# A change to a kernel

A Trainium2 kernel in Tile. Each change is traced through the code before it is run; then its result is given, and at the end why.

## The inputs

From the reference program:

~~~python
D_MODEL = 1024
BATCH = 1
SEQ = 512
DEPTH = 1
GRID_W = 64
WIN_H_MAX = 8
WIN_W = 16
ATTN_HEADS = 8
ATTN_HEAD_DIM = 64
ATTN_WIDTH = ATTN_HEADS * ATTN_HEAD_DIM
DN_HEADS = 4
DN_HEAD_DIM = 128
DN_WIDTH = DN_HEADS * DN_HEAD_DIM
DN_CONV = 5
DN_CHUNK = 64
D_MIX = ATTN_WIDTH + DN_WIDTH
IN_COLS = 3 * ATTN_WIDTH + 4 * DN_WIDTH + 4 * DN_HEADS
N_GROUPS = 8
EXPERTS_PER_GROUP = 8
N_EXPERTS = N_GROUPS * EXPERTS_PER_GROUP
TOP_K_IN_GROUP = 2
D_EXPERT = D_MODEL // 4
MOE_BLOCK = 256
EPS = 1e-6
ML_HEADS = 4
ML_HEAD_DIM = 256
ML_W = ML_HEADS * ML_HEAD_DIM
ML_CHUNK = 64
SC_W = D_MODEL
CONV_K = 3
SB_HEADS = 16
SB_HEAD_DIM = 64
SB_W = SB_HEADS * SB_HEAD_DIM
SB_BLOCK = 128
N_BRANCH = 3
D_FF = 4 * D_MODEL
SPLIT_SIZES = (ML_W, ML_W, ML_W, ML_W, ML_HEADS, ML_HEADS,
               SC_W, SC_W, SC_W,
               SB_W, SB_W, SB_W,
               D_MODEL, D_MODEL, D_MODEL)
N_IN = sum(SPLIT_SIZES)
_drawn_inputs = setup_inputs
def setup_inputs(seed=0):
    out = dict(first_inputs(seed))
    for name, value in second_inputs(seed + 1).items():
        if name != "x":
            out[name + "_2"] = value
    return out
def setup_inputs(seed=0):
    import zlib
    import numpy as np
    out = dict(_drawn_inputs(seed))
    spreads = {}
    factors = {'ln1_g': 2.751,
     'attn_q_norm_g': 3.846,
     'attn_k_norm_g': 4.367,
     'attn_out_norm_g': 11.996,
     'dn_out_norm_g': 5.118,
     'ln2_g': 3.954,
     'router_group_b': 6.877,
     'router_expert_b': 4.398,
     'ml_norm_g_2': 149.328,
     'norm_mlp_g_2': 10.296,
     'norm_final_g_2': 23.435,
     'conv_w_2': 2.881,
     'w_sc_proj_2': 2.892,
     'w_sb_proj_2': 4.328}
    for name, (base, spread) in spreads.items():
        noise = np.random.default_rng([zlib.crc32(name.encode()), seed]).standard_normal(out[name].shape)
        drawn = base * np.exp(spread * noise) if base else spread * noise
        out[name] = __import__('jax').numpy.asarray(drawn.astype(out[name].dtype))
    for name, factor in factors.items():
        out[name] = (out[name] * factor).astype(out[name].dtype)
    return out
~~~

## The kernel

This version passes the check below. Parts that the changes do not touch are left out, as marked.

~~~python
import math
from collections import deque
from contextlib import ExitStack
from itertools import chain
import concourse.bass as bass
import concourse.tile as tile
from concourse import mybir
from concourse._compat import with_exitstack
F32 = mybir.dt.float32
F32R = mybir.dt.float32r
BF16 = mybir.dt.bfloat16
I32 = mybir.dt.int32
U32 = mybir.dt.uint32
AF = mybir.ActivationFunctionType
OP = mybir.AluOpType
AX = mybir.AxisListType
PSUM = bass.MemoryType.PSUM
SEQ = 512
D = 1024
EPS = 1e-6
NEG = -1.0e30
def drain(g):
    for _ in g:
        pass
def together(*gens):
    live = list(gens)
    while live:
        live = [g for g in live if next(g, g) is not g]
def pad(dense, g):
# ... lines 30 to 34 left out
    drain(dense)
def merge(*gens):
    live = [[0.0, i, g, w] for i, (g, w) in enumerate(gens)]
# ... lines 38 to 50 left out
class Parts:
    def __init__(self, hi, lo):
        self.hl = (hi, lo)
    def __getitem__(self, i):
        p, a, k, t = i
        return self.hl[a][p, k, t]
class Kern:
    def __init__(self, ctx, tc, A, out, dbg):
        self.ctx, self.tc, self.nc, self.A, self.out, self.dbg = ctx, tc, tc.nc, A, out, dbg
        nc = tc.nc
        self.TE, self.VE, self.SE, self.GE, self.SY = nc.tensor, nc.vector, nc.scalar, nc.gpsimd, nc.sync
        self.flip = 0
        self.pstag = "ps"
        self.specs, self.sptr = [], 0
        self.loaded = {"job": deque(), "moe": deque(), "sum": deque()}
# ... lines 66 to 72 stand in the diff
            self.GE.dma_start(self.dbg[name], ap)
    def copy(self, o, i, eng=None):
        if eng is None:
# ... lines 76 to 79 left out
        elif eng == "g":
            self.GE.tensor_copy(o, i)
        else:
            self.SE.copy(o, i)
    def bcast_rows(self, src, n):
        return bass.AP(tensor=src.tensor, offset=src.offset, ap=[[0, 128], [1, n]])
    def add_load(self, ring, fn, kind="job"):
        self.specs.append((ring, fn, kind))
# ... lines 88 to 94 stand in the diff
            t = self.ring_pool[ring].tile([128, 2048], F32, name="raw" + ring, tag=dict(H="hl", O="ob").get(ring, "raw" + ring))
            fn(t)
            self.loaded[kind].append((ring, t))
    def get(self, kind="job"):
        if not self.loaded[kind]:
            self.prefetch()
        return self.loaded[kind].popleft()
    def release(self, ring):
        self.free[ring] += 1
        self.prefetch()
    def ld_fm(self, src, c0, w=256):
# ... lines 106 to 108 left out
        self.add_load("A", f)
# ... lines 110 to 114 left out
    def add_job(self, view, kind, mm, last, parts=None):
# ... lines 116 to 122 left out
    def presplit(self, upto):
        while self.jsplit < min(upto, self.jlimit):
            j = self.jobs[self.jsplit]
            if j[3] != "second":
                self.cur_raw = self.get()
            ring, raw = self.cur_raw
            src = j[0](raw)
            if j[1] == "fm":
                hl = self.hlp.tile([128, 2, 8, 128], F32R, name="hl_fm", tag="hl")
            elif j[1] == "whole":
                hi, lo = hl = j[5]()
            elif j[1] == "tm":
                hl = self.hlp.tile([128, 2, 2, 512], F32R, name="hl_tm", tag="hl")
            else:
                hl = self.hlp.tile([128, 2, 8, 128], F32R, name="hl_nr", tag="hl")
            if j[1] == "nr":
                self.VE.tensor_copy(hl, self.zeros[:, None, None, :].to_broadcast([128, 2, 8, 128]))
                for (o, s) in src:
                    n = s.shape[2]
                    self.VE.tensor_copy(hl[:, 0, :, o:o + n], s)
                    self.VE.tensor_sub(hl[:, 1, :, o:o + n], s, hl[:, 0, :, o:o + n].bitcast(F32))
            else:
                if j[1] != "whole":
                    hi, lo = hl[:, 0], hl[:, 1]
                self.split(src, hi, lo)
            j[4] = hl
            if j[3] != "first":
                self.release(ring)
            self.jsplit += 1
    def run_jobs(self, n, look=2):
        for _ in range(n):
            self.presplit(self.jptr + 1 + look)
            j = self.jobs[self.jptr]
            self.jptr += 1
            yield from j[2](j[4])
            j[4] = None
# ... lines 159 to 162 left out
        ps = [pool.tile([128, 512], F32, name="acc", tag=tag) for _ in range(n)]
# ... lines 164 to 179 left out
    def tail(self):
        for look in (3, 5, 5, 5, 5, 2):
            yield from self.run_jobs(1, look)
# ... lines 183 to 192 left out
    def catch_up(self, all=True):
# ... lines 194 to 197 left out
        ps = self.pacc.tile([128, 512], F32, name="acc", tag=self.atag)
# ... lines 199 to 223 left out
    def tm(self, src, c0, evac, hsrc, rows=1024, r0=0, k0=0, close=True):
        st = {}
        nu = rows // 512
        for u in range(nu):
            self.ld_tm(src, r0 + u * 512, c0)
            for m in range(2):
                def view(raw, m=m):
                    return raw.rearrange("p (k c) -> p k c", k=4)[:, 2 * m:2 * m + 2, :]
                def mm(hl, u=u, m=m):
                    h = hsrc()
                    first, last = (u == 0 and m == 0), (u == nu - 1 and m == 1)
                    if first:
                        st["ps"] = [self.pacc.tile([128, 512], F32, name="acc", tag=self.atag)
                                    for _ in range(4)]
# ... lines 238 to 282 left out
        nc, A = self.nc, self.A
        cp = self.cp
        jp = tp.tile([128, 128], F32, name="jp")
        self.GE.iota(jp, pattern=[[1, 128]], base=0, channel_multiplier=-1,
                     allow_small_or_imprecise_dtypes=True)
        jq = tp.tile([128, 128], F32, name="jq")
        self.GE.iota(jq, pattern=[[1, 128]], base=-127, channel_multiplier=1,
                     allow_small_or_imprecise_dtypes=True)
# ... lines 291 to 329 left out
        ps = self.psm.tile([128, 128], F32, name="pvr", tag="ps")
# ... lines 331 to 336 left out
    def gain(self, pool, name, src):
        t = pool.tile([128, 1024], F32, name=name)
        self.SY.dma_start(t, self.bcast_rows(src, 1024))
        return t
    def rstd(self, pool, ss, n, scale, tag, bufs=1):
        t = pool.tile([128, n], F32, name="rs_" + tag, tag="rs_" + tag, bufs=bufs)
        self.VE.tensor_scalar(t, ss, scale, EPS, op0=OP.mult, op1=OP.add)
        self.GE.tensor_tensor(t, t, self.mhalf[:, :n], op=OP.pow)
        return t
    def norm_T(self, xsrc, gain, hl, pool, c0=0, c1=4, bufs=2):
        for c in range(c0, c1):
            drain(self.norm_block(xsrc(c), c, gain, hl, pool, bufs))
    def norm_block(self, x, c, gain, hl, pool, bufs=2):
# ... lines 350 to 352 left out
        rs = self.rstd(pool, ss, 1, 1.0 / D, "n", 4)
# ... lines 354 to 368 left out
    def front(self):
        tc, A = self.tc, self.A
# ... lines 371 to 377 left out
        dram = self.ctx.enter_context(tc.tile_pool(name="dram", bufs=1, space=bass.MemoryType.DRAM))
        self.yd = dram.tile([1024, 1024], F32, name="yd")
        self.hd = dram.tile([512, 1024], F32, name="hd")
# ... lines 381 to 401 left out
        self.tm(A["w_out"], 0, lambda c, ps: self.ev_out(c, 0, ps), lambda: self.yT)
        self.tm_whole(A["w_out"], 512, lambda c, ps: self.ev_out(c, 1, ps), lambda: self.yT,
                      lambda: Parts(fr.tile([128, 8, 512], F32R, name="whole0", tag="u1"),
# ... lines 405 to 414 stand in the diff
            self.SY.dma_start(row, A["ln1_g"].rearrange("(a b) -> a b", a=1))
            xs = []
            for c in range(4):
                xt = s0.tile([128, 1024], F32, name="x_in%d" % c)
                src = bass.AP(tensor=x.tensor, offset=x.offset + c * 16 * D, ap=[[64 * D, 8], [D, 16], [1, D]])
                (self.SE if c % 2 else self.SY).dma_start(xt, src)
                xs.append(xt)
            self.prefetch()
            self.consts(s0)
            g1 = [self.pacc.tile([128, 512], F32, name="g1", tag=self.atag) for _ in range(2)]
# ... lines 425 to 433 left out
        with tc.tile_pool(name="s1", bufs=1, reuse_waits="tile") as self.s1:
            drain(self.run_jobs(7))
# ... lines 436 to 440 left out
            drain(self.run_jobs(15))
            drain(prep)
            drain(self.run_jobs(4))
# ... lines 444 to 469 left out
        self.dump("yd", self.yTd.bitcast(F32).rearrange("p a k t -> p (a k t)"))
# ... lines 471 to 474 left out
        self.x1 = self.X1.__enter__().tile([128, 4, 1024], F32, name="x1")
        for c in range(4):
# ... lines 477 to 482 stand in the diff
        self.ring_pool["C"] = self.RC.__enter__()
        self.ring_pool["O"] = self.kp
        self.free["C"], self.free["O"] = 4, 1
        self.prefetch()
# ... lines 487 to 499 stand in the diff
        s = slice(nh * 512, nh * 512 + 512)
        self.VE.tensor_add(self.x1[:, c, s], ps, self.x1[:, c, s])
# ... lines 502 to 507 left out
    def ev_conv(self, j, ps):
        VE, SE = self.VE, self.SE
        raw = self.t2("cv_raw")
        VE.memset(raw[:, 0:2], 0.0)
        VE.memset(raw[:, 514:516], 0.0)
        SE.copy(self.perm(raw[:, 2:514]), ps.rearrange("p (b r i) -> p b r i", b=4, r=8))
# ... lines 514 to 523 left out
        self.SE.activation(th, ps, AF.Tanh, scale=0.5)
        self.VE.scalar_tensor_tensor(th, th, 1.0, ps, op0=OP.add, op1=OP.mult)
# ... lines 526 to 538 left out
    def na_bias(self):
        VE = self.VE
        with self.tc.tile_pool(name="nb", bufs=1, reuse_waits="tile") as nb:
# ... lines 542 to 569 left out
    def headnorm(self, ps, dst):
        s1, VE, SE = self.s1, self.VE, self.SE
# ... lines 572 to 576 left out
        VE.tensor_reduce(ss, v(sq), axis=AX.X, op=OP.add)
        rs = self.rstd(s1, ss, 8, 1.0 / 64, "hn", 2)
# ... lines 579 to 617 left out
        TE, VE, SE, na = self.TE, self.VE, self.SE, self.na
# ... lines 619 to 662 left out
    def na_out(self, cb, po, sm):
        TE, VE, SE, na = self.TE, self.VE, self.SE, self.na
        rc = na.tile([128, 8], F32, name="na_rc", tag="na_rc", bufs=2)
        VE.reciprocal(rc, sm)
        at = na.tile([128, 512], F32, name="na_at", tag="na_at", bufs=1)
# ... lines 668 to 671 left out
        SE.activation(sq, at, AF.Square, accum_out=ss)
        rs = self.rstd(na, ss, 1, 1.0 / 512, "na")
        VE.tensor_scalar(at, at, rs, None, op0=OP.mult)
        py = self.psm.tile([128, 4, 128], F32, name="na_py", tag="ps")
# ... lines 676 to 680 left out
    def dn_prep(self):
        TE, VE, SE, GE, dt, cs_, A = self.TE, self.VE, self.SE, self.GE, self.s1, self.cs, self.A
        tab = self.dtab
        names = ("g", "lbeta", "gc", "gtot", "rowA", "rowQ", "colB", "beta", "s1", "s2", "ks", "eg")
        T = self.T = {n: tab[:, i, :] for i, n in enumerate(names)}
# ... lines 686 to 698 left out
        VE.scalar_tensor_tensor(xx, xx, 0.0, xa, op0=OP.max, op1=OP.add)
# ... lines 700 to 748 left out
        self.GE.affine_select(dd, dd, pattern=[[0, 4], [sg, 128]], channel_multiplier=-sg, base=0,
                              compare_op=OP.is_gt if strict else OP.is_ge, fill=-1000.0)
        self.SE.activation(dd, dd, AF.Exp)
    def dn_tri(self):
        TE, VE, dt, cs_ = self.TE, self.VE, self.s1, self.cs
# ... lines 754 to 757 left out
        for c in range(4):
# ... lines 759 to 764 left out
            for d in range(2):
# ... lines 766 to 772 left out
                us = slice(u0, u0 + 4)
# ... lines 774 to 786 left out
    def dn_inv(self):
        TE, VE, SE, GE, dt = self.TE, self.VE, self.SE, self.GE, self.cs
        DG = dt.tile([128, 32, 32], F32, name="DG")
        VE.transpose(DG.rearrange("p a b -> p (a b)"), self.DGi.rearrange("p a b -> p (a b)"))
        X = dt.tile([128, 32, 32], F32, name="Xs")
# ... lines 792 to 803 left out
        P = u2[:, 3072:4096].rearrange("p (a b) -> p a b", a=32)
# ... lines 805 to 811 left out
        F, B = slice(0, 16), slice(16, 32)
# ... lines 813 to 825 left out
        def banks(name, n, a):
            t = [self.psm.tile([128, a, 512 // a], F32, name=name, tag="ps") for _ in range(min(n, 3))]
            if n == 4:
                t.append(self.psm.tile([128, a, 512 // a], F32, name=name, tag="nao", bufs=1))
            return t
        for us in (F, B):
# ... lines 832 to 841 left out
        for us in (F, B):
# ... lines 843 to 858 left out
        for half in range(2):
            us = slice(8 * half, 8 * half + 8)
# ... lines 861 to 868 left out
        for half in range(2):
            us = slice(8 * half, 8 * half + 8)
# ... lines 871 to 886 left out
    def dn_scan(self):
        TE, VE, SE, GE, ds, T = self.TE, self.VE, self.SE, self.GE, self.ds, self.T
# ... lines 889 to 896 left out
        us = lambda s, d: d * 16 + chunks[s][d] * 4
# ... lines 898 to 971 left out
    def dn_q(self, s, d, S, oacc, done, us, cols, chunks, bc):
        TE, VE, T = self.TE, self.VE, self.T
# ... lines 974 to 983 left out
    def dn_out(self, c, o):
        TE, VE, SE, ds = self.TE, self.VE, self.SE, self.ds
# ... lines 986 to 988 left out
        VE.tensor_reduce(ss, sq, axis=AX.X, op=OP.add)
        rs = self.rstd(ds, ss, 4, 1.0 / 128, "do")
# ... lines 991 to 1005 left out
                          else src.rearrange("o (p j) c -> p (o j c)", j=2))
    def moe_loads(self):
# ... lines 1008 to 1015 stand in the diff
            if left == 14:
                for c in range(4):
# ... lines 1018 to 1025 stand in the diff
        TE, VE, SE, GE, A, tc = self.TE, self.VE, self.SE, self.GE, self.A, self.tc
        self.rankE = mo.tile([128, 4, 64], F32, name="rankE")
        self.E = mo.tile([128, 2, 4, 64], F32, name="E")
# ... lines 1029 to 1032 left out
        self.more = mo.tile([128, 1], I32, name="more")
        self.slots = mo.tile([128, 2, 32], F32, name="slots")
        self.dest = mo.tile([128, 32], U32, name="dest")
# ... lines 1036 to 1038 left out
        self.G = {1: mo.tile([128, 1024], F32, name="G1")}
        GE.memset(self.G[1], 0.0)
        self.i512 = mo.tile([128, 512], F32, name="i512")
        GE.iota(self.i512, pattern=[[1, 512]], base=0, channel_multiplier=0, allow_small_or_imprecise_dtypes=True)
# ... lines 1043 to 1050 left out
        gtb = rt.tile([128, 128], BF16, name="gtb")
        VE.tensor_copy(gtb, self.ge)
        oneb = rt.tile([128, 1], BF16, name="oneb")
# ... lines 1054 to 1056 left out
        GE.iota(val, pattern=[[512, 2], [128, 4]], base=-1024, channel_multiplier=1, allow_small_or_imprecise_dtypes=True)
        lg = rt.tile([128, 4, 72], F32, name="lg")
        mx = mo.tile([128, 4, 8], F32, name="mx")
        ix = rt.tile([128, 4, 8], U32, name="ix")
        m2 = mo.tile([128, 4, 8], F32, name="m2")
# ... lines 1062 to 1068 stand in the diff
        i8 = rt.tile([128, 8], F32, name="i8")
        GE.iota(i8, pattern=[[8, 8]], base=0, channel_multiplier=0, allow_small_or_imprecise_dtypes=True)
        E = self.E
        pc = self.pacc.tile([128, 5, 64], F32, name="r_cum", tag=self.atag)
        rss = rt.tile([128, 4], F32, name="r_ss")
        rs = rt.tile([128, 4], F32, name="rs_r")
        hT = {}
        def length(c):
            sq = self.kp.tile([128, 1024], BF16, name="r_sq", tag="to", bufs=2)
            SE.activation(sq, self.x1[:, c, :], AF.Square, accum_out=rss[:, c:c + 1])
            VE.tensor_scalar(rs[:, c:c + 1], rss[:, c:c + 1], 1.0 / D, EPS, op0=OP.mult, op1=OP.add)
            GE.tensor_tensor(rs[:, c:c + 1], rs[:, c:c + 1], self.mhalf[:, 0:1], op=OP.pow)
# ... lines 1081 to 1092 left out
        def choose(c, pl):
            VE.scalar_tensor_tensor(lg[:, c, :], pl, rs[:, c:c + 1], rb, op0=OP.mult, op1=OP.add)
            yield
            VE.max(mx[:, c, :], lg[:, c, 0:8])
            yield
            VE.max_index(ix[:, c, :], mx[:, c, :], lg[:, c, 0:8])
            yield
            VE.tensor_scalar(gs[:, c:c + 1], ix[:, c, 0:1], 8.0, None, op0=OP.mult)
# ... lines 1101 to 1110 stand in the diff
            VE.max_index(i2[:, c, :], m2[:, c, :], ing[:, c, :])
            yield
            VE.tensor_scalar(ef[:, c, :], i2[:, c, 0:2], gs[:, c:c + 1], None, op0=OP.add)
# ... lines 1114 to 1117 left out
            VE.tensor_tensor(Eb[:, c], E[:, 0, c], E[:, 1, c], op=OP.add)
            yield
        hh = {}
        def high(c):
            hh[c] = rt.tile([128, 8, 128], F32, name="hh", tag="hh", bufs=2)
            x = self.x1[:, c, :].rearrange("t (p k) -> t k p", k=8)
            SE.activation(hh[c], x, AF.Copy, scale=rs[:, c:c + 1])
            SE.dma_start(self.hd[c * 128:(c + 1) * 128, :], hh[c].rearrange("t k p -> t (k p)"))
        def count(c):
# ... lines 1127 to 1131 left out
                    TE.matmul(pc[:, 4, :], oneb, Eb[:, cc, :], start=(cc == 0), stop=(cc == 3))
            VE.tensor_tensor(self.rankE[:, c], pc[:, c, :], Eb[:, c], op=OP.mult)
            VE.tensor_tensor(oh0[:, c], self.iota1[:, None, :].to_broadcast([128, 2, 64]),
# ... lines 1135 to 1141 stand in the diff
                             self.rk[:, :, c, None].to_broadcast([128, 2, 64]), op=OP.is_equal)
            VE.tensor_tensor(self.Ev[:, :, c, 0], E[:, :, c], val[:, :, c, None].to_broadcast([128, 2, 64]), op=OP.mult)
            if c == 3:
                self.lists(0)
                self.fetch(1)
                VE.tensor_copy(self.cnt, pc[:, 4, :])
                GE.tensor_copy(self.lg8, lg[:, :, 0:8])
        oh0 = mo.tile([128, 4, 2, 64], F32, name="oneh0")
        self.g0 = []
        def first(c):
            if c == 0:
                self.g0 += [self.psm.tile([128, 4, 128], F32, name="g_ps", tag=t, **k)
                            for t, k in (("nao", dict(bufs=1)), ("ps", {}))]
# ... lines 1155 to 1157 left out
        def route(c):
            if c < 3:
                length(c)
                def look():
                    pl = logits(c)
                    drain(choose(c, pl))
# ... lines 1164 to 1176 left out
            drain(choose(3, pl))
# ... lines 1178 to 1182 left out
    def places(self, pool, kp):
        VE, SE = self.VE, self.SE
        st = pool.tile([128, 8], F32, name="st")
        VE.tensor_reduce(st[:, 7:8], self.cnt, axis=AX.X, op=OP.max)
        VE.tensor_scalar(st[:, 0:7], self.iota1[:, 0:7], 64.0, None, op0=OP.mult)
        VE.tensor_tensor(st[:, 0:7], st[:, 0:7], st[:, 7:8].to_broadcast([128, 7]), op=OP.is_lt)
        VE.tensor_reduce(st[:, 7:8], st[:, 0:7], axis=AX.X, op=OP.add)
        VE.tensor_copy(self.more, st[:, 7:8])
        mx, m2 = self.mx, self.m2
        g3 = pool.tile([128, 3, 4], F32, name="g3")
        gp, e1, dn = (g3[:, i, :] for i in range(3))
        ge = self.lg8
        VE.tensor_tensor(ge, ge, mx[:, :, 0:1].to_broadcast([128, 4, 8]), op=OP.subtract)
        SE.activation(ge, ge, AF.Exp)
        VE.tensor_reduce(gp, ge, axis=AX.X, op=OP.add)
        VE.reciprocal(gp, gp)
        VE.tensor_sub(e1, m2[:, :, 1], m2[:, :, 0])
        SE.activation(e1, e1, AF.Exp)
        VE.tensor_scalar(dn, e1, 1.0, None, op0=OP.add)
        VE.reciprocal(dn, dn)
        VE.tensor_mul(self.gates[:, 0, :], gp, dn)
        VE.tensor_mul(self.gates[:, 1, :], self.gates[:, 0, :], e1)
# ... lines 1205 to 1211 stand in the diff
        for n in range(8):
            k, c = divmod(n, 4)
            for o in range(2):
                self.TE.matmul(ps[64 * o:64 * o + 64], self.R[:, k, c, :], self.Ev[:, k, c, i, o::2],
                               start=(n == 0), stop=(n == 7))
        if i:
            VE.tensor_copy(self.slots[:, 1], ps)
            return
        d = self.d32
        VE.tensor_scalar(d, ps, 1024.0, None, op0=OP.add)
        VE.tensor_scalar(self.slots[:, 0], d, 512.0, -512.0, op0=OP.is_ge, op1=OP.mult)
        VE.tensor_add(self.slots[:, 0], self.slots[:, 0], d)
        VE.tensor_copy(self.tok, self.slots[:, 0])
        VE.tensor_copy(self.dest, d)
    def fetch(self, p, ix=None):
        self.GE.indirect_dma_start(
            out=self.G[p % 2][:, :], out_offset=None, in_=self.hd[:, :],
            in_offset=bass.IndirectOffsetOnAxis(ap=self.tok[:, p:p + 1] if ix is None else ix, axis=0),
            bounds_check=511, oob_is_err=False)
    def turned(self, pool, g):
        xt = pool.tile([128, 8, 128], F32, name="XT", tag="XT", bufs=2)
        for b in range(2):
            ps = self.psm.tile([128, 4, 128], F32, name="g_ps", tag="ps")
            for k in range(4):
                self.TE.transpose(ps[:, k, :], g[:, (4 * b + k) * 128:(4 * b + k + 1) * 128], self.ident)
            self.gathered(xt, ps, b)
        return xt
# ... lines 1239 to 1241 left out
    def gate_up(self, pool, xt, w):
        TE, VE, SE = self.TE, self.VE, self.SE
        pg = self.psm.tile([128, 512], F32, name="gu", tag="ps")
        for m, k, e in [(m, k, e) for m in range(2) for k in range(8) for e in range(2)]:
            if m and not k and not e:
                yield
            TE.matmul(pg[64 * e:64 * e + 64, m * 256:(m + 1) * 256], xt[:, k, 64 * e:64 * e + 64],
                      w[2 * m + e][:, k * 256:(k + 1) * 256], start=(m == 0 and k == 0),
                      stop=(m == 1 and k == 7), skip_group_check=True)
        sg = pool.tile([128, 256], F32, name="sg", tag="sg")
        SE.activation(sg, pg[:, 0:256], AF.Silu)
        hd = pool.tile([128, 2, 128], F32, name="hd", tag="hd")
        VE.tensor_tensor(hd, sg.rearrange("s (p j) -> s j p", j=2), pg[:, 256:512].rearrange("s (p j) -> s j p", j=2),
                         op=OP.mult)
        yield hd
    def hid_T(self, pool, hd):
        ps = self.psm.tile([128, 2, 128], F32, name="h_ps", tag="ps")
        for j in range(2):
            self.TE.transpose(ps[:, j, :], hd[:, j, :], self.ident)
        ht = pool.tile([128, 2, 128], F32, name="ht", tag="ht", bufs=2)
        self.VE.tensor_copy(ht, ps)
        return ht
    def down(self, ht, w, sl, to, ob):
        TE, VE, SE = self.TE, self.VE, self.SE
        if to is not None:
            VE.tensor_scalar(to, self.i512, sl[:, 0:1], None, op0=OP.is_equal)
        for nh in range(2):
            s = slice(nh * 512, nh * 512 + 512)
            po = self.pacc.tile([128, 512], F32, name="dn_o", tag=self.atag)
            for j in range(2):
                for e in range(2):
                    TE.matmul(po[64 * e:64 * e + 64, :], ht[:, j, 64 * e:64 * e + 64],
                              w[e].rearrange("p (j c) -> p j c", j=2)[:, j, s], start=(j == 0), stop=(j == 1))
            if to is None:
                SE.activation(ob[:, s], po, AF.Copy, scale=sl[:, 1:2])
                continue
            SE.activation(ob[:, 0, s], po, AF.Copy, scale=sl[:, 1:2])
# ... lines 1279 to 1290 stand in the diff
        tc = self.tc
        kp = self.kp
        W = tc.tile_pool(name="mw", bufs=1, reuse_waits="tile")
        mw = W.__enter__()
        self.G[0] = mw.tile([128, 1024], F32, name="G0")
        self.GE.memset(self.G[0], 0.0)
# ... lines 1297 to 1374 stand in the diff
            ring, t = self.get("sum")
            for k in range(2):
                self.VE.tensor_add(self.x1[:, c, :], self.x1[:, c, :], t[:, k * 1024:(k + 1) * 1024])
            self.release(ring)
    def moe_rest(self, mg):
        nc, tc, VE, A = self.nc, self.tc, self.VE, self.A
        with tc.For_i(0, self.rounds) as _:
            VE.tensor_scalar(self.rk, self.rk, -64.0, None, op0=OP.add)
# ... lines 1383 to 1385 left out
            for i in range(2):
                self.lists(i)
            with tc.For_i(0, 32) as p:
                tk = mg.tile([128, 1], U32, name="tk")
                VE.tensor_copy(tk, self.tok[:, bass.ds(p, 1)])
                sl = mg.tile([128, 2], F32, name="sl")
# ... lines 1392 to 1394 left out
                xt = self.turned(mg, self.G[0])
                w = []
                for n in range(6):
                    t = self.ring_pool["B"].tile([128, 2048], F32, name="rawB", tag="rawB")
                    e = bass.ds(p * 2 + n % 2, 1)
                    if n < 4:
                        self.ld_gu(t, e, ("gate", "up")[n // 2])
                    else:
                        self.ld_down(t, e)
                    w.append(t)
                for hd in self.gate_up(mg, xt, w[:4]):
                    pass
# ... lines 1407 to 1413 stand in the diff
    def b2_loads(self):
        A = self.A
        w2 = A["w_in_2"]
        hs = lambda: self.hT2
# ... lines 1418 to 1444 left out
        def up(q):
            for j in range(4):
                self.fm(A["w_up_2"], 1024 * q + 256 * j,
                        [lambda ps, q=q, j=2 * j + m: self.ev_up(q, j, ps) for m in range(2)], lambda: self.hT4)
        def down(q):
            for nh in range(2):
                if q == 3 and nh == 1:
                    self.tm_whole(A["w_down_2"], 512, lambda c, ps: self.ev_res(c, 1, ps, True), lambda: self.uT[3],
                                  lambda: self.b2.tile([128, 2, 8, 512], F32R, name="whole", tag="hT"), r0=1024 * q)
                else:
                    self.tm(A["w_down_2"], nh * 512, lambda c, ps, nh=nh: self.ev_res(c, nh, ps),
                            lambda q=q: self.uT[q], r0=1024 * q)
# ... lines 1457 to 1464 left out
    def b2_consts(self, p, sb):
        VE = self.VE
        def r(name, fn, dt=BF16, p=p):
# ... lines 1468 to 1479 left out
        for i in range(2):
            self.GE.dma_start(self.bif[:, i:i + 1], self.A["b_if_2"][4 * i:4 * i + 4].rearrange("(a b) -> a b", b=1))
    def norm_results(self, gain, hl, pool):
        tc = self.tc
        E = mybir.EngineType
        self.adds_ps = lambda: self.pat.tile([128, 512], F32, name="cb_l", tag="at")
        nb = [self.norm_block(self.x1[:, c, :], c, gain, hl, pool, 4) for c in range(4)]
        with tc.manual_schedule(engines={E.PE, E.DVE, E.Activation}):
            next(self.adds)
            self.SE.copy(pool.tile([1, 1], F32, name="pin"), self.x1[0:1, 0, 0:1])
            tab = tc.keep_in_program_order(self.SE.preload_act_table_set("natural_log_exp_and_others"))
            self.after_tab = tc.issue_after(tab.ins)
            self.after_tab.__enter__()
# ... lines 1493 to 1499 stand in the diff
        self.second_block()
        self.after_tab.__exit__(None, None, None)
    def second_block(self):
        tc, A = self.tc, self.A
# ... lines 1504 to 1509 left out
        self.pstag = "at"
        with tc.tile_pool(name="b2h", bufs=1, reuse_waits="tile") as bh:
            self.hT2 = b2.tile([128, 2, 8, 512], F32R, name="hT2", tag="hT")
# ... lines 1513 to 1520 stand in the diff
                self.sbt, self.gate_t = {}, {}
                drain(self.first)
                drain(self.run_jobs(1))
                with tc.issue_after(self.normed.ins):
                    self.b2_consts(bh, self.sb)
                drain(self.run_jobs(2))
                with tc.manual_schedule(engines={mybir.EngineType.PE}):
                    for g in range(4):
                        pad(self.run_jobs(6 if g < 3 else 8), self.sb_group(g))
            self.dump("ysb", self.yA.bitcast(F32).rearrange("p a k t -> p (a k t)"))
            drain(self.run_jobs(8))
            with tc.tile_pool(name="ml", bufs=1, reuse_waits="tile") as self.ml:
                self.mlt = {}
                drain(self.run_jobs(9))
                for h in range(4):
                    drain(merge((self.run_jobs(8), 1.0), (self.ml_head(h), 1.0)))
                drain(self.run_jobs(8))
            self.dump("yml", self.yA.bitcast(F32).rearrange("p a k t -> p (a k t)"))
            with tc.tile_pool(name="sc", bufs=1, reuse_waits="tile") as self.sc:
                self.sct = {}
                self.yB = self.sc.tile([128, 2, 8, 512], F32R, name="yB", tag="yB")
                drain(self.run_jobs(24))
                self.dump("ysc", self.yB.bitcast(F32).rearrange("p a k t -> p (a k t)"))
                self.yM = self.yA
                drain(self.run_jobs(16))
# ... lines 1546 to 1552 left out
                with tc.tile_pool(name="mln", bufs=1, reuse_waits="tile") as self.bn:
                    self.gm = self.gain(self.bn, "g_mlp", A["norm_mlp_g_2"])
                    self.hT4 = b2.tile([128, 2, 8, 512], F32R, name="hT4", tag="hT")
                    with tc.manual_schedule(engines={mybir.EngineType.PE}):
                        drain(self.run_jobs(2))
                        drain(self.tail())
# ... lines 1559 to 1563 left out
        with tc.tile_pool(name="mlp", bufs=1, reuse_waits="tile") as mp:
# ... lines 1565 to 1569 left out
            drain(first)
            drain(self.run_jobs(55))
            drain(self.tail())
# ... lines 1573 to 1576 left out
        TE, VE, SE, sb = self.TE, self.VE, self.SE, self.sb
# ... lines 1578 to 1598 left out
        return [self.pat.tile([128, 512], F32, name=name, tag="at") for _ in range(3)]
# ... lines 1600 to 1602 left out
        VE, sb = self.VE, self.sb
# ... lines 1604 to 1615 left out
    def sb_pair(self, hp):
        TE, VE, SE, GE, sb = self.TE, self.VE, self.SE, self.GE, self.sb
# ... lines 1618 to 1637 left out
        sp = []
        for e in range(2):
# ... lines 1640 to 1646 left out
            hl = sb.tile([128, 2, 1280], F32R, name="sb_hl", tag="sb_hl", bufs=2)
# ... lines 1648 to 1658 left out
        for e in range(2):
            t, hl, sm = sp[e]
# ... lines 1661 to 1700 left out
                self.gate_q = self.ml.tile([128, 4, 512], F32, name="gate", tag=nm, bufs=1)
            t = self.gate_q[:, j % 4, :]
        else:
            t = self.sc.tile([128, 512], F32, name="gate", tag="gate", bufs=2)
# ... lines 1705 to 1708 left out
        VE = self.VE
# ... lines 1710 to 1714 left out
        VE.tensor_tensor(t, t, ps, op=OP.mult)
# ... lines 1716 to 1718 left out
    def ev_if(self, ps):
        TE, VE, SE, ml = self.TE, self.VE, self.SE, self.ml
        it = ml.tile([128, 2, 512], F32, name="ml_i", tag="ml_y", bufs=1)[0:4, 0, :]
        VE.tensor_scalar(it, ps[0:4, :], self.bif[:, 0:1], None, op0=OP.add)
        tmp = ml.tile([128, 1280], F32, name="ml_f", tag="ml_P", bufs=1)
# ... lines 1724 to 1730 left out
        VE.scalar_tensor_tensor(t, ft, 0.0, t, op0=OP.min, op1=OP.subtract)
        on = self.ones[0:4, 0:1].to_broadcast([4, 512])
        VE.tensor_tensor_scan(ft, on, t, 0.0, op0=OP.mult, op1=OP.add)
        VE.tensor_sub(it, it, ft)
        VE.tensor_tensor_scan(t, it, it, 0.0, op0=OP.max, op1=OP.max)
# ... lines 1736 to 1751 left out
        TE, VE, SE, ml = self.TE, self.VE, self.SE, self.ml
# ... lines 1753 to 1771 left out
    def ml_head(self, h):
        TE, VE, SE, ml = self.TE, self.VE, self.SE, self.ml
        self.catch_up()
        q, k, v, og = (self.mlt.pop((n, h)) for n in "qkvo")
        sel = self.pick[:, h:h + 1].to_broadcast([36, 128])
# ... lines 1777 to 1783 left out
        P = ml.tile([128, 1280], F32, name="ml_P", tag="ml_P", bufs=1)
# ... lines 1785 to 1799 left out
        TE.matmul(pm, sel, self.GM[1], start=True, stop=True)
# ... lines 1801 to 1818 left out
        VE.tensor_tensor(rd, pd, rd, op=OP.max)
# ... lines 1820 to 1830 left out
        rs = P[:, 0:512]
        SE.activation(rs, pr, AF.Ln, scale=1.0 / 256, bias=self.epsc)
        SE.activation(rs, rs, AF.Exp, scale=-0.5)
# ... lines 1834 to 1839 left out
        VE, SE, sc = self.VE, self.SE, self.sc
# ... lines 1841 to 1857 left out
    def ev_res(self, c, nh, ps, last=False):
# ... lines 1859 to 1869 left out
    def ev_mid(self, c, ps):
# ... lines 1871 to 1874 left out
        self.defer(lambda: drain(g), 4)
# ... lines 1876 to 1884 left out
def kernel_fn(ctx: ExitStack, tc: tile.TileContext, A, out, dbg=None):
    k = Kern(ctx, tc, A, out, dbg)
    k.cp = ctx.enter_context(tc.tile_pool(name="consts", bufs=1))
    k.hlp = ctx.enter_context(tc.tile_pool(name="hlp", bufs=3, side="right"))
    k.ring_pool = {"A": ctx.enter_context(tc.tile_pool(name="ringA", bufs=2)), "H": k.hlp}
    k.free["A"] = 2
    with tc.tile_pool(name="pacc", bufs=4, space=PSUM) as k.pacc, tc.tile_pool(name="psm", bufs=3, space=PSUM) as k.psm:
# ... lines 1892 to 1907 left out
def kernel(**inputs):
# ... lines 1909 to 1912 left out
    arrays, A = {}, {}
    for name, a in layout(inputs).items():
        arrays["in_%s_dram" % name] = a
        A[name] = nc.dram_tensor("in_%s_dram" % name, a.shape, mybir.dt.from_np(a.dtype),
# ... lines 1917 to 1922 left out
~~~

## The check

Each version is built for the chip and then run in the instruction-level simulator with its race detector on. The run must end, and the outputs must be finite and agree with the reference within bounds. A version can fail by a data race, a semaphore race, a deadlock, NaN or inf, wrong values, a read of memory that it has not written, or a refusal by the build. The simulator fills memory that was never written with NaN and refuses most reads of bytes that still belong to an earlier tile. Tile gives a tile its slot at its first write; tiles of one tag take their slots in the order in which the code first writes them, while other ready work may be reordered; a deadlock over slots is found when the kernel is built. The race detector takes semaphore waits and drains, with what follows from them, as order. Queue order serves between TensorE's matmuls and transposes, except in the row-tile case below; on another engine it does not order a compute instruction's write after an earlier compute instruction's read, whatever the distance. It also counts as data races, when nothing orders them, two engines on one PSUM bank and 32-partition quadrant, reads included; two matmuls from different row tiles of one tiling mode into one bank and quadrant; and two Pool instructions in which different Q7 cores both read or both write the same 16 partitions, the cores being counted from each operand's start partition. A wait on an engine's compute instruction covers its earlier compute instructions. Most reads of SBUF or PSUM bytes last written under another tensor's name are refused, padding included.

## Change 1, to the kernel above

~~~diff
--- before.py
+++ after.py
@@ -66,7 +66,7 @@
         self.free = {}
         self.later = deque()
         self.step = 0
-        self.scattered = self.idle_pool = False
+        self.scattered = self.idle_pool = self.hold = False
         self.jobs, self.jsplit, self.jptr = [], 0, 0
     def dump(self, name, ap):
         if self.dbg and name in self.dbg:
@@ -88,7 +88,7 @@
     def prefetch(self):
         while self.sptr < len(self.specs):
             ring, fn, kind = self.specs[self.sptr]
-            if self.free.get(ring, 0) <= 0 or kind == "sum" and not self.scattered:
+            if self.free.get(ring, 0) <= 0 or kind == "sum" and not self.scattered or kind == "job" and self.hold:
                 return
             self.free[ring] -= 1
             self.sptr += 1
@@ -405,10 +405,7 @@
                                     self.tt.tile([128, 8, 512], F32R, name="whole1", tag="TT")))
         self.jlimit = len(self.jobs)
         self.moe_loads()
-        n = len(self.specs)
         self.b2_loads()
-        sp = self.specs
-        sp[n - 2:n + 2] = sp[n:n + 2] + sp[n - 2:n]
         x = A["x"]
         with tc.tile_pool(name="s0", bufs=1) as s0:
             row = s0.tile([1, 1024], F32, name="g1")
@@ -477,6 +474,7 @@
             self.SY.dma_start(self.x1[:, c, :], x[c * 128:(c + 1) * 128, :])
         self.KP = tc.tile_pool(name="res", bufs=1, side="right", reuse_waits="tile")
         self.kp = self.KP.__enter__()
+        self.g_mix = self.gain(self.kp, "g_mix", A["norm_mix_g_2"])
         self.M = tc.tile_pool(name="mo", bufs=1, side="right", reuse_waits="tile")
         mo = self.M.__enter__()
         self.RC = tc.tile_pool(name="ringC", bufs=4, side="right", reuse_waits="tile")
@@ -487,13 +485,16 @@
         with tc.tile_pool(name="rt", bufs=1, side="right", reuse_waits="tile") as rt:
             self.router(mo, rt)
             drain(self.run_jobs(2))
-            drain(self.tail())
+            for i, look in enumerate((3, 5, 5, 5, 5, 2)):
+                drain(self.run_jobs(1, look))
+                if i == 1:
+                    self.free["H"] = 3
+                    self.prefetch()
         TP.__exit__(None, None, None)
         L.__exit__(None, None, None)
         self.RB = tc.tile_pool(name="ringB", bufs=8, reuse_waits="tile")
         self.ring_pool["B"] = self.RB.__enter__()
         self.free["B"] = 8
-        self.free["H"] = 3
         self.prefetch()
         self.dump("x1", self.x1.rearrange("p c d -> p (c d)"))
     def ev_out(self, c, nh, ps):
@@ -1008,8 +1009,9 @@
         us = []
         gu = lambda p, nm: [lambda t, e=2 * p + e: self.ld_gu(t, e, nm) for e in range(2)]
         dn = lambda p: [lambda t, e=2 * p + e: self.ld_down(t, e) for e in range(2)]
-        for p in range(31):
-            us += gu(p, "gate") + (dn(p - 1) if p else []) + gu(p, "up")
+        us += gu(0, "gate") + gu(0, "up") + dn(0) + gu(1, "gate") + gu(1, "up")
+        for p in range(2, 31):
+            us += gu(p, "gate") + dn(p - 1) + gu(p, "up")
         us += gu(31, "gate") + gu(31, "up") + dn(30) + dn(31)
         for n, f in enumerate(us):
             left = len(us) - n
@@ -1018,8 +1020,8 @@
                     self.add_load("B", lambda t, c=c: self.SY.dma_start(
                         t.rearrange("p (k d) -> p k d", k=2),
                         self.yd[:, :].rearrange("(k c p) d -> c p k d", k=2, c=4)[c]), "sum")
-            ring = "O" if n == 0 else "CCCCAABBHBBHBBHBB"[(n - 1) % 17]
-            if left <= 8 or left <= 32 and ring == "A":
+            ring = "O" if n == 0 else "CCCCAAHHHBBBBBBBB"[(n - 1) % 17]
+            if left <= 8 or left <= 20 and ring == "A":
                 ring = "B"
             self.add_load(ring, f, "moe")
     def router(self, mo, rt):
@@ -1062,7 +1064,7 @@
         i2 = rt.tile([128, 4, 8], U32, name="i2")
         gs = rt.tile([128, 4], F32, name="gs")
         oh = rt.tile([128, 4, 8], F32, name="oh")
-        sel = rt.tile([128, 4, 8, 8], F32, name="sel")
+        sel = rt.tile([128, 8, 8], F32, name="sel")
         ing = rt.tile([128, 4, 8], F32, name="ing")
         ef = rt.tile([128, 4, 2], F32, name="ef")
         Eb = rt.tile([128, 4, 64], BF16, name="Eb")
@@ -1101,10 +1103,10 @@
             yield
             VE.tensor_scalar(oh[:, c, :], i8, gs[:, c:c + 1], None, op0=OP.is_equal)
             yield
-            VE.tensor_tensor(sel[:, c], lg[:, c, 8:72].rearrange("p (g j) -> p g j", g=8),
+            VE.tensor_tensor(sel, lg[:, c, 8:72].rearrange("p (g j) -> p g j", g=8),
                              oh[:, c, :, None].to_broadcast([128, 8, 8]), op=OP.mult)
             yield
-            VE.tensor_reduce(ing[:, c], sel[:, c].rearrange("p g j -> p j g"), axis=AX.X, op=OP.add)
+            VE.tensor_reduce(ing[:, c], sel.rearrange("p g j -> p j g"), axis=AX.X, op=OP.add)
             yield
             VE.max(m2[:, c, :], ing[:, c, :])
             yield
@@ -1135,7 +1137,7 @@
                              self.rankE[:, c, 0:2, None].to_broadcast([128, 2, 64]), op=OP.is_equal)
             if c == 3:
                 first(3)
-            tmp = rt.tile([128, 2, 64], F32, name="r_tmp", tag="r_tmp", bufs=2)
+            tmp = rt.tile([128, 2, 64], F32, name="r_tmp", tag="r_tmp", bufs=1)
             VE.tensor_tensor(tmp, E[:, :, c], self.rankE[:, c, None, :].to_broadcast([128, 2, 64]), op=OP.mult)
             VE.tensor_reduce(self.rk[:, :, c], tmp, axis=AX.X, op=OP.add)
             VE.tensor_tensor(self.R[:, :, c], self.iota1[:, None, :].to_broadcast([128, 2, 64]),
@@ -1205,7 +1207,6 @@
         for k in range(2):
             VE.tensor_tensor(self.Ev[:, k, :, 1, :], self.E[:, k], self.gates[:, k, :, None].to_broadcast([128, 4, 64]),
                              op=OP.mult)
-        self.lists(1)
     def lists(self, i):
         VE = self.VE
         ps = self.psm.tile([128, 32], F32, name="r_l", tag="ps")
@@ -1279,12 +1280,14 @@
             VE.scalar_tensor_tensor(ob[:, 1, s], po, sl[:, 1:2], ob[:, 0, s].bitcast(F32), op0=OP.mult, op1=OP.subtract)
     def adds_ps(self):
         return self.pacc.tile([128, 512], F32, name="cb_l", tag=self.atag)
-    def add_results(self, to, ob):
+    def add_results(self, rs):
         for c, nh in [(c, nh) for c in range(4) for nh in range(2)]:
             s = slice(nh * 512, nh * 512 + 512)
             ps = self.adds_ps()
-            for a in range(2):
-                self.TE.matmul(ps, to[:, c * 128:(c + 1) * 128], ob[:, a, s], start=(a == 0), stop=(a == 1))
+            for i, (to, ob) in enumerate(rs):
+                for a in range(2):
+                    self.TE.matmul(ps, to[:, c * 128:(c + 1) * 128], ob[:, a, s], start=(i == 0 and a == 0),
+                                   stop=(i == len(rs) - 1 and a == 1))
             self.VE.tensor_add(self.x1[:, c, s], self.x1[:, c, s], ps)
             yield
     def moe(self):
@@ -1297,78 +1300,83 @@
         xt = mw.tile([128, 8, 128], F32, name="XT", tag="XT", bufs=2)
         for b in range(2):
             self.gathered(xt, self.g0[b], b)
-        obs = None
+        obs = []
+        def gate(p):
+            w = [self.get("moe") for _ in range(2)]
+            wt = [t for _, t in w]
+            gu = self.gate_up(mw, xt, wt)
+            next(gu)
+            for ring, _ in w:
+                self.release(ring)
+            return gu, wt
+        def up(gu, wt):
+            w = [self.get("moe") for _ in range(2)]
+            wt.extend(t for _, t in w)
+            hd = next(gu)
+            for ring, _ in w:
+                self.release(ring)
+            return hd
+        def finish(r, ht):
+            w = [self.get("moe") for _ in range(2)]
+            wt = [t for _, t in w]
+            sl = self.slots[:, :, r]
+            if r < self.FAR:
+                if not obs:
+                    obs.append(kp.tile([128, 2048], F32, name="obs", tag="ob"))
+                ob = obs[0][:, r % 2 * 1024:r % 2 * 1024 + 1024]
+                self.down(ht, wt, sl, None, ob)
+                self.GE.indirect_dma_start(
+                    out=self.yd[:, :], out_offset=bass.IndirectOffsetOnAxis(ap=self.dest[:, r:r + 1], axis=0),
+                    in_=ob, in_offset=None, bounds_check=1023, oob_is_err=False)
+                self.scattered = r == self.FAR - 1
+                res = []
+            else:
+                to = kp.tile([128, 512], F32R, name="to", tag="to", bufs=2)
+                ob = kp.tile([128, 2, 1024], F32R, name="ob", tag="ob")
+                self.down(ht, wt, sl, to, ob)
+                res = [(to, ob)]
+            for ring, _ in w:
+                self.release(ring)
+            return res
+        self.hold = True
         with tc.manual_schedule(engines={mybir.EngineType.PE}):
-            ht, adds = None, iter(())
-            for p in range(33):
+            for p in range(32):
                 if p + 2 < 32:
                     self.fetch(p + 2)
-                if p < 32:
-                    w = [self.get("moe") for _ in range(2)]
-                    wt = [t for _, t in w]
-                    gu = self.gate_up(mw, xt, wt)
-                    next(gu)
-                    for ring, _ in w:
-                        self.release(ring)
-                    if not p:
-                        self.places(mw, kp)
-                        self.rounds = tc.nc.values_load(self.more[0:1, 0:1], min_val=0, max_val=7,
-                                                        skip_runtime_bounds_check_because="a count of at most seven comparisons")
+                if not p:
+                    self.places(mw, kp)
+                    self.rounds = tc.nc.values_load(self.more[0:1, 0:1], min_val=0, max_val=7,
+                                                    skip_runtime_bounds_check_because="a count of at most seven comparisons")
+                gu = gate(p)
                 if p == 30:
                     self.take_results(0, 2)
-                def up():
-                    w = [self.get("moe") for _ in range(2)]
-                    wt.extend(t for _, t in w)
-                    hd = next(gu)
-                    for ring, _ in w:
-                        self.release(ring)
-                    return hd
-                if p == 31:
-                    hd2 = up()
-                if 0 < p < 32:
-                    ht = self.hid_T(mw, hd)
-                if p == 31:
-                    hd = hd2
-                elif p == 32:
-                    self.jlimit = len(self.jobs)
-                    self.idle_pool = True
-                    self.presplit(self.jptr + 3)
-                    self.idle_pool = False
-                if p:
-                    wd = [self.get("moe") for _ in range(2)]
-                    wl = [t for _, t in wd]
-                    sl = self.slots[:, :, p - 1]
-                    if p <= self.FAR:
-                        if obs is None:
-                            obs = kp.tile([128, 2048], F32, name="obs", tag="ob")
-                        ob = obs[:, p % 2 * 1024:p % 2 * 1024 + 1024]
-                        self.down(ht, wl, sl, None, ob)
-                        self.GE.indirect_dma_start(
-                            out=self.yd[:, :], out_offset=bass.IndirectOffsetOnAxis(ap=self.dest[:, p - 1:p], axis=0),
-                            in_=ob, in_offset=None, bounds_check=1023, oob_is_err=False)
-                        self.scattered = p == self.FAR
-                    else:
-                        to = kp.tile([128, 512], F32R, name="to", tag="to", bufs=2)
-                        ob = kp.tile([128, 2, 1024], F32R, name="ob", tag="ob")
-                        self.down(ht, wl, sl, to, ob)
-                        adds = self.add_results(to, ob)
-                    for ring, _ in wd:
-                        self.release(ring)
-                if p < 31:
-                    xt = self.turned(mw, self.G[(p + 1) % 2])
-                    hd = up()
+                if p in (0, 31):
+                    last, hd = (hd, up(*gu)) if p else (None, up(*gu))
+                    if not p:
+                        self.lists(1)
+                        finish(0, self.hid_T(mw, hd))
+                        xt = self.turned(mw, self.G[1])
+                        continue
+                    ht = self.hid_T(mw, last), self.hid_T(mw, hd)
+                    drain(self.add_results(finish(30, ht[0])))
+                    adds = finish(31, ht[1])
+                    break
+                res = finish(p - 1, self.hid_T(mw, hd)) if p > 1 else []
+                xt = self.turned(mw, self.G[(p + 1) % 2])
+                hd = up(*gu)
                 if p == 30:
                     self.take_results(2, 4)
-                if p == 31:
-                    ht = self.hid_T(mw, hd)
-                if p < 32:
-                    drain(adds)
+                if res:
+                    drain(self.add_results(res))
         self.moe_rest(mw)
+        self.jlimit = len(self.jobs)
+        self.hold = False
+        self.prefetch()
         W.__exit__(None, None, None)
         self.RC.__exit__(None, None, None)
         self.M.__exit__(None, None, None)
         self.RB.__exit__(None, None, None)
-        self.adds = adds
+        self.adds = self.add_results(adds)
     FAR = 26
     def take_results(self, c0, c1):
         for c in range(c0, c1):
@@ -1407,7 +1415,7 @@
                 ob = self.ring_pool["B"].tile([128, 2, 1024], F32R, name="obB", tag="rawB")
                 to = self.ring_pool["B"].tile([128, 2048], F32R, name="toB", tag="rawB")
                 self.down(self.hid_T(mg, hd), w[4:], sl, to[:, 0:512], ob)
-                drain(self.add_results(to[:, 0:512], ob))
+                drain(self.add_results([(to[:, 0:512], ob)]))
     REG = ((0, 0, 512), (1, 0, 384), (2, 0, 256), (1, 384, 128))
     FLAT = (0, 512, 1024, 896)
     BANKS = ((0, 512), (512, 512), (1024, 256))
@@ -1493,7 +1501,12 @@
             next(self.adds)
             ad = self.adds
             first = self.halves(3, self.pat, "at")
-            for g in "aa0aa10aa2101233f2f3f":
+            for g in "aa0aa10aa2s10s1233f2f3f":
+                if g == "s":
+                    self.idle_pool = True
+                    self.presplit(self.jsplit + 1)
+                    self.idle_pool = False
+                    continue
                 next(ad if g == "a" else first if g == "f" else nb[int(g)])
             self.first = first
     def second(self):
@@ -1513,8 +1526,7 @@
             self.merged = bh.tile([128, 8, 512], F32, name="merged")
             self.yA = bh.tile([128, 2, 8, 512], F32R, name="yA")
             with tc.tile_pool(name="b2n", bufs=1, reuse_waits="tile") as bn:
-                g = self.gain(bn, "g_mix", A["norm_mix_g_2"])
-                self.norm_results(g, self.hT2, bn)
+                self.norm_results(self.g_mix, self.hT2, bn)
             self.KP.__exit__(None, None, None)
             self.dump("x2", self.x1.rearrange("p c d -> p (c d)"))
             with tc.tile_pool(name="sb", bufs=1, reuse_waits="tile") as self.sb:
~~~

### Trace

1. Hunks in order.
 - `__init__` adds `self.hold`; `prefetch` now also returns for a "job" spec while `hold` is set.
 - `front` drops the swap of two moe specs with two job specs, and loads `g_mix` (4 KiB per partition) into `kp`. It unrolls `tail()` and moves `self.free["H"] = 3` to after tail trip 1.
 - `moe_loads` puts dn0 before gate1 and changes the ring string to `"CCCCAAHHHBBBBBBBB"`. The A to B limit becomes `left <= 20`.
 - `router` shrinks `sel` to one [128, 8, 8] tile and `r_tmp` to one buffer.
 - `places` loses `lists(1)`, and `add_results` takes a list.
 - `moe` is rewritten with `gate`, `up`, `finish`; job loads and `jlimit` follow `moe_rest`.
 - `norm_results` gets two "s" marks that presplit a job each. `second_block` uses `self.g_mix` instead of a tile in `bn`.

2. Does the order of loads match the order of gets? `us` is gate0, up0, dn0, gate1, up1 (10 entries, n=0..9), then gate p, dn(p-1), up p for p=2..30 (six each), then gate31, up31, dn30, dn31: 10+174+8=192.
 - Trip p=0: `gate(0)`, `up`, `finish(0,...)`, `continue`.
 - Trip p=1: `gate(1)`, then `res = ... if p > 1 else []`, so no down weights, then `up`.
 - Trip p=2: gate2, `finish(1,...)`, up2. Middle trip p=15 is gate15, dn14, up15.
 - Trip p=31: gate31, up31, `finish(30, ht[0])`, `finish(31, ht[1])`.
 All agree, so each weight reaches the right matmul.

3. Can `popleft` in `get` find an empty deque? The pattern has 17 places and the free counts are C 4, A 2, H 3, B 8, so entry n waits for n-17. `O` serves only n=0.
 - The four "sum" specs stand before n=178 (`left == 14`), which is gate30. `scattered` turns true in `finish(25)` at p=26, whose down weights are n=156 and 157, before `self.release(ring)`. At that point prefetch has reached at most n=174, so the sums are not yet due.
 - Tail of B: 163..170 are the last full group. Then come 175 and 176 (A turned B), four sums, 180..187, and 188..191 (C turned B). Freeing 163..170 admits 175, 176, sums 0..3, 180 and 181. Freeing 175 and 176 (p=29 use) admits 182 and 183.
 - At p=30, gate30 (178, 179) are H tiles. `take_results(0, 2)` frees two, admitting 184 and 185. Down 29 (180, 181) admits 186 and 187; up30 admits 188 and 189; `take_results(2, 4)` admits 190 and 191.
 Every get has its load issued. Tile takes any freed slot of the tag, so sums 2 and 3, which are still held, do not block 186.

4. Do the H loads come too early, on slots of tag `hl` that a job still needs? At tail trip 1, `presplit(self.jptr + 1 + 5)` is called with five jobs left, so it reaches past `jlimit`: every job before the moe is split by then. `tm` of 1024 rows makes four jobs (`nu` 2 times `m` 2). Two ran in `run_jobs(2)` and two in tail trips 0 and 1, leaving the "whole" jobs, whose `j[5]()` returns tiles of `u1` and `TT`. No later `hl` tile precedes the H loads, and the readers of the old ones are already traced. For their slots the loads wait for the old tiles' last readers, the matmuls. A's two slots are free by then too, so the in-order pointer gets past n=5 and 6. Lines 183-192 might belong to `tail`; they are left out. Its printed loop is reproduced exactly.

5. Is a single `sel` safe across c? `choose` yields between writing and reducing `sel`, so two interleaved generators would destroy each other's values. The printed callers are `drain(choose(c, pl))` inside `look` for c<3 and `drain(choose(3, pl))`, which between them cover all four c. Each runs to the end at once, so the write and the reduce of one c stay adjacent, and Tile orders the next write after the reduce. `r_tmp` with one buffer is written and reduced by consecutive lines. Both close.

6. Who writes `slots[:, 1]` before `finish(0)`? `lists(1)` at p=0, directly before it; it reads `Ev[..., 1, ...]`, written by `places` before `gate(0)`. `self.tok` and `self.dest` come from `lists(0)` in `count`. `places` reads `lg8` and `cnt`, copied at c == 3. `values_load` reads `more`, written in `places`; its inputs come from router matmuls already issued, so program order on PE cannot cycle.

7. G buffers: `fetch(2)` writes G[0] at p=0, while the xt of p=0 came from `g0`. `turned(G[1])` is traced at p=0 and `fetch(3)` into G[1] at p=1, after that read. `turned(G[0])` at p=1 reads row block 2. That read leads `fetch(4)` at p=2. The last is `turned(G[1])` at p=30, which reads 31. Parity holds.

8. Tag `hd` has one slot (`mw` has `bufs=1`). At p=31 `up(*gu)` writes hd31 while hd30 is read only later by `self.hid_T(mw, last)`. Does that lock? The hd31 write on VectorE waits for hd30's transposes. On PE, in program order, those follow the up31 matmuls and precede the transposes of hd31, and they need neither hd31 nor its copy. The pg31 bank waits for the hd31 write, but the two `h_ps` tiles use the other two slots of tag `ps`. There is no cycle. `ht` has two buffers for the two results.

9. `ob` has one slot. O's raw tile is released after gate0, before `obs` is first written. `obs` halves alternate by `r % 2`; the first F32R `ob` at r=26 waits for the last scatter. ob30 is read by a drained `add_results` before ob31 is written. For a list of one, start falls on a=0 and stop on a=1, as needed. `moe_rest` passes `[(to[:, 0:512], ob)]`, which fits the new signature.

10. `self.adds` is a generator with eight yields: two `next` calls and six "a" marks in the new string, so all eight blocks are added. Its lazy body reads `to` and `ob` in `kp`, alive until `KP.__exit__`. `g_mix` lives in `kp` too; its DMA is issued once under that name and its reads by `norm_block` precede the exit.

11. The "s" marks: `hold` is false and `prefetch` ran after `jlimit` was raised, so A's two slots hold job loads. Two jobs are split into `hl` slots whose H tiles (last n=177..179) were read by p=30. ScalarE in program order waits on those DMAs. Whether `halves` splits the third job itself lies in lines left out; `presplit` is its natural source, but this cannot be settled here.

12. Space: router phase grows by 4096 − 768 − 512 = 2816 bytes per partition, the moe phase by 4096. The Trainium skill's SBUF page gives about 208 KiB usable on trn2. Constants and parts of `mo`, `L` and `TP` are left out, so the total cannot be formed. `bn` loses 4096 later. The printed tiles of the moe phase, with R 64 wide, come to about 202 KiB before the constants. The margin is thin, but no overflow is shown.

13. Weighing: no order, slot or name fault was found. The remaining risks are build space (step 12) and the unseen `halves` (step 11). The riskiest new access is the H load into `hl` during the tail. It is closed by `presplit` having split every job by trip 1, with only "whole" jobs left after it. The forecast is a pass.

Verdict before the run: it passes the check (chance of passing: 80 in 100).

### Result

The version passed the check. It also gave the right result on a Trainium2 chip.

## Why change 1 passed

A near version deadlocked:

~~~text
DeadlockException: Deadlock detected!
Tile rawB_6975 (needed by I-6888, BassTileLoopBlock from kernel.py::1395) is waiting for a slot of tag 'rawB' (without tag= or offset=, a tile's tag is its name) of pool 'ringB' (bufs=8); only 1 of that tag's slots is held (by buf_6762), but this control-flow block can't start until as many are free as its body uses.
Tile rawA_7201 (needed by I-7202, InstDMACopy from kernel.py::112) is waiting for a slot of tag 'rawA' (without tag= or offset=, a tile's tag is its name) of pool 'ringA' (bufs=2); all of that tag's slots are held by rawA_7078, rawA_7080.
[cut]
~~~

From that version to this one:

~~~diff
--- before.py
+++ after.py
@@ -63,5 +63,5 @@
         self.pstag = "ps"
         self.specs, self.sptr = [], 0
-        self.loaded = {"job": deque(), "moe": deque(), "sum": deque(), "buf": deque()}
+        self.loaded = {"job": deque(), "moe": deque(), "sum": deque()}
         self.free = {}
         self.later = deque()
@@ -93,10 +93,6 @@
             self.free[ring] -= 1
             self.sptr += 1
-            tag = dict(H="hl", O="ob").get(ring, "raw" + ring)
-            if kind == "buf":
-                t = self.ring_pool[ring].tile([128, 2, 1024], F32R, name="buf", tag=tag)
-            else:
-                t = self.ring_pool[ring].tile([128, 2048], F32, name="raw" + ring, tag=tag)
-                fn(t)
+            t = self.ring_pool[ring].tile([128, 2048], F32, name="raw" + ring, tag=dict(H="hl", O="ob").get(ring, "raw" + ring))
+            fn(t)
             self.loaded[kind].append((ring, t))
     def get(self, kind="job"):
@@ -1025,6 +1021,4 @@
                         t.rearrange("p (k d) -> p k d", k=2),
                         self.yd[:, :].rearrange("(k c p) d -> c p k d", k=2, c=4)[c]), "sum")
-            if left == 4:
-                self.add_load("B", None, "buf")
             ring = "O" if n == 0 else "CCCCAAHHHBBBBBBBB"[(n - 1) % 17]
             if left <= 8 or left <= 20 and ring == "A":
@@ -1339,5 +1333,5 @@
             else:
                 to = kp.tile([128, 512], F32R, name="to", tag="to", bufs=2)
-                ob = self.get("buf")[1] if r == 30 else kp.tile([128, 2, 1024], F32R, name="ob", tag="ob")
+                ob = kp.tile([128, 2, 1024], F32R, name="ob", tag="ob")
                 self.down(ht, wt, sl, to, ob)
                 res = [(to, ob)]
@@ -1365,6 +1359,6 @@
                         continue
                     ht = self.hid_T(mw, last), self.hid_T(mw, hd)
-                    adds = finish(30, ht[0])
-                    adds += finish(31, ht[1])
+                    drain(self.add_results(finish(30, ht[0])))
+                    adds = finish(31, ht[1])
                     break
                 res = finish(p - 1, self.hid_T(mw, hd)) if p > 1 else []
~~~

The tightest place is ring B at `moe_rest`. One trip of its inner loop takes six `rawB` tiles for `w`, then `obB` and `toB`, all under `tag="rawB"`: 6 + 2 = 8, and `ringB` has `bufs=8`. The message states the rule: the block "can't start until as many are free as its body uses". So no B tile may outlive the main loop.

The near version broke this. It placed a "buf" tile in ring B, used it as `ob` for r == 30, and joined both results in `adds`. Those were consumed only through `self.adds` in `norm_results`, after `moe_rest`. The message names the pair: `rawB_6975` for the loop block, with one slot held by `buf_6762`. Only seven were free, and the reads that would free the eighth are traced after the loop and are held behind it here. The `rawA_7201` line is likely a consequence: the jobs that would free `rawA_7078` and `rawA_7080` are traced after the loop.

Here `finish` always takes its `ob` from `kp`, and `drain(self.add_results(finish(30, ht[0])))` reads result 30 before `finish(31, ht[1])` rewrites that one slot. Only result 31 crosses the loop. It lies in `kp`, under tags the loop does not take, and every B weight has been read by then.

The trace in hindsight. The forecast was right. Step 9 came nearest: "ob30 is read by a drained `add_results` before ob31 is written" names the deciding line, but only for the `ob` slot. No step counted the eight `rawB` slots of the `moe_rest` loop, and step 13 ranked the `hl` load as riskiest, so the real risk stayed open.



Recounted and holding: 192 loads, the ring positions of step 3, eight adds in step 10, 2816 bytes in step 12. Step 4 rested partly on left-out lines for the A slots, step 11 on the unseen `halves`, step 12 on unprinted shapes. The pass settles that the space fits and that the two "s" splits build and run.

To carry over. When a change moves a result buffer into a ring or defers its reader past a dynamic loop, count the slots of each tag that the loop body takes against `bufs`, less every tile still unread when the loop starts.
